# A change to a kernel

A Trainium2 kernel in raw Bass for eight cores. Each change is traced through the code before it is run; then its result is given, and at the end why.

## The inputs

From the reference program:

~~~python
D_MODEL = 1024
BATCH = 8
SEQ = 2048
DEPTH = 4
DEC_BATCH = 128
DEC_SEQ = 8
PAST_LEN = 16384
N_MIXERS = 3
N_A = (DEPTH + 2) // 3
N_B = (DEPTH + 1) // 3
N_C = DEPTH // 3
CONV_W = 3
CHUNK = 128
B_HEADS = 4
B_HEAD_DIM = D_MODEL // B_HEADS
POOL_WINDOWS = (2, 4, 8, 16)
POOL_GROUPS = len(POOL_WINDOWS)
POOL_GROUP_DIM = D_MODEL // POOL_GROUPS
POOL_STATE = max(POOL_WINDOWS) - 1
D_FF = 2816
EPS = 1e-6
def setup_inputs(seed: int = 0) -> dict:
    key = jax.random.key(seed)
    ks = jax.random.split(key, 24)
    nrm = lambda k, shape, s: jax.random.normal(k, shape, jnp.float32) * s
    D = D_MODEL
    return {
        "x_prompt": nrm(ks[0], (BATCH, SEQ, D), 1.0),
        "x_sample": nrm(ks[1], (DEC_BATCH, DEC_SEQ, D), 1.0),
        "state_shortconv": nrm(ks[2], (N_A, DEC_BATCH, CONV_W - 1, D), 1.0),
        "state_pool": nrm(ks[3], (N_C, DEC_BATCH, POOL_STATE, D), 1.0),
        "state_ffnconv": nrm(ks[4], (DEPTH, DEC_BATCH, CONV_W - 1, D_FF), 1.0),
        "g_mix": 1.0 + nrm(ks[5], (DEPTH, D), 0.05),
        "g_ffn": 1.0 + nrm(ks[6], (DEPTH, D), 0.05),
        "g_final": 1.0 + nrm(ks[7], (D,), 0.05),
        "a_w_in": nrm(ks[8], (N_A, D, 3 * D), D ** -0.5),
        "a_conv": nrm(ks[9], (N_A, CONV_W, D), CONV_W ** -0.5),
        "a_w_out": nrm(ks[10], (N_A, D, D), D ** -0.5),
        "b_w_in": nrm(ks[11], (N_B, D, 2 * D), D ** -0.5),
        "b_g_v": 1.0 + nrm(ks[12], (N_B, D), 0.05),
        "b_w_s": nrm(ks[13], (N_B, B_HEADS, CHUNK, CHUNK), CHUNK ** -0.5),
        "b_bias": 1.0 + nrm(ks[14], (N_B, B_HEADS, CHUNK), 0.1),
        "b_w_out": nrm(ks[15], (N_B, D, D), D ** -0.5),
        "c_w_group": nrm(ks[16], (N_C, POOL_GROUPS, POOL_GROUP_DIM, POOL_GROUP_DIM), POOL_GROUP_DIM ** -0.5),
        "c_scale": 1.0 + nrm(ks[17], (N_C, D), 0.1),
        "f_w_up": nrm(ks[18], (DEPTH, D, 2 * D_FF), D ** -0.5),
        "f_conv": nrm(ks[19], (DEPTH, CONV_W, D_FF), CONV_W ** -0.5),
        "f_conv_b": nrm(ks[20], (DEPTH, D_FF), 0.02),
        "f_w_down": nrm(ks[21], (DEPTH, D_FF, D), D_FF ** -0.5),
    }
~~~

## The kernel

This version passes the check below. Parts that the changes do not touch are left out, as marked.

~~~python
from contextlib import ExitStack
import numpy as np
import concourse.bass as bass
import concourse.mybir as mybir
from concourse.bass_utils import run_bass_kernel_spmd
F32 = mybir.dt.float32
BF16 = mybir.dt.bfloat16
ALU = mybir.AluOpType
AF = mybir.ActivationFunctionType
D = 1024
KC = 8
DFF = 2816
MC = 22
DEPTH = 4
EPS = 1e-6
SEQ = 2048
NSEQ = 16
DSEQ = 8
TP = 1024
T0 = TP + NSEQ * DSEQ
NCORES = 8
WIN = (2, 4, 8, 16)
PV_GM = 0
PV_GF = 32
PV_GFIN = 64
PV_AC = 72
PV_CS = 120
PV_FC = 128
PV_FB = 392
PV_N = 480
def _kp(w, cols):
    k = w.shape[0] // 128
    return np.ascontiguousarray(w[:, cols].reshape(k, 128, -1).transpose(1, 0, 2))
LANES = ((0, 512), (512, 512), (1024, 128))
RING = 132
NLOADSEM = 16
def load_plan():
    plan = []
    for i in range(DEPTH):
        kind = i % 3
        if kind == 0:
            plan += [("ain", i, jc, 24) for jc in range(KC)]
            plan += [("out", i, q, 16) for q in range(4)]
        elif kind == 1:
            plan += [("bv", i, h, 32) for h in range(2)]
            plan += [("bu", i, q, 16) for q in range(4)]
            plan += [("out", i, q, 16) for q in range(4)]
        else:
            plan.append(("cg", i, 0, 16))
        plan += [("up", i, m, 16) for m in range(MC)]
        plan += [("dn", i, mo, 22) for mo in range(KC)]
    return plan
def pack_stream(inp):
    parts = []
    for kind, i, x, _ in load_plan():
# ... lines 56 to 73 left out
    return np.concatenate(parts, axis=1)
class Piece:
    __slots__ = ("kind", "key", "eng", "us", "info", "after", "left", "nexts", "rank", "takes", "gives",
                 "signals", "start", "end", "ready", "load", "order", "frees", "late")
    def __init__(self, kind, key, eng, us, rank, info):
        self.kind, self.key, self.eng, self.us, self.rank, self.info = kind, key, eng, us, rank, info
        self.after, self.nexts, self.late = [], [], []
        self.takes = self.gives = self.load = None
        self.signals = ()
        self.frees, self.order = False, None
        self.start = self.end = self.ready = 0.0
class Order:
    def __init__(self):
        self.pieces = []
        self.by = {}
        self.nth = {}
        self.loads = load_plan()
        self.first_load = {(k, i, x): j for j, (k, i, x, _) in enumerate(self.loads)}
    def add(self, kind, key, eng, us, after=(), rank=5, takes=None, gives=None, signals=(), load=None, late=(), **info):
        p = Piece(kind, key, eng, us, rank, info)
        p.takes, p.gives, p.signals, p.load = takes, gives, signals, load
        p.after = [a for a in after if a is not None]
        p.late = list(late)
        self.pieces.append(p)
        self.by[(kind,) + key] = p
        return p
    def lanes(self):
        mm = (0.2158, 0.2158, 0.0558)
        self.tail = [None, None, None]
        self.kept = {}
        for pi in range(2):
            for t in range(3 if pi == 0 else 2):
                self.lane(pi, t, mm[t])
    def pe(self, kind, key, us, t, **kw):
        p = self.add(kind, key, "pe", us, rank=(1, 3, 2)[t], t=t, **kw)
        if self.tail[t] is not None:
            p.after.append(self.tail[t])
        self.tail[t] = p
        return p
    def cost(self, t, wide, narrow):
        return wide if t < 2 else narrow
    def lane(self, pi, t, mm):
        sq = []
        for c in range(KC):
            ld = self.add("xin", (pi, c, t), "sp", self.cost(t, 0.8, 0.25),
                          after=[self.by.get(("yst", pi - 1, c, t))], rank=t, signals=(f"xin{c}_{t}",), pi=pi, c=c, t=t)
            sq.append(ld)
        self.squares(pi, "m0", t, sq)
        for i in range(DEPTH):
            kind = i % 3
            name = f"m{i}"
            if kind == 0:
                h = self.norm(pi, name, t, PV_GM + i * 8, "h")
                inner = self.conv(pi, i, t, "ain", KC, h, mm)
                res = self.outs(pi, i, t, "out", inner, mm, KC)
            elif kind == 1:
                h = self.norm(pi, name, t, PV_GM + i * 8, "h")
                inner = self.spatial(pi, i, t, h, mm)
                res = self.outs(pi, i, t, "out", inner, mm, KC)
            else:
                h = self.norm(pi, name, t, PV_GM + i * 8, "pool")
                res = self.groups(pi, i, t, h, mm)
            self.squares(pi, f"f{i}", t, res)
            h = self.norm(pi, f"f{i}", t, PV_GF + i * 8, "h")
            inner = self.conv(pi, i, t, "up", MC, h, mm)
            res = self.outs(pi, i, t, "dn", inner, mm, MC)
            self.squares(pi, f"m{i + 1}", t, res)
        self.norm(pi, f"m{DEPTH}", t, PV_GFIN, "y")
    def squares(self, pi, name, t, src):
        key = (pi, name, t)
        both = self.by.get(("res", pi, 2, "cg", 7, t)) if name == "f2" else None
        last = None
        for c in range(KC):
            s = self.add("sq", key + (c,), "act", self.cost(t, 0.55, 0.23), after=[src[c]], rank=1 if c == 7 else 4,
                         takes="sq" if 0 < c < 7 else None, signals=("sq",), c=c, t=t, name=name, pi=pi,
                         src=src[c].kind, skey=src[c].key)
            if c == 0:
                last = s
            elif c < 7:
                last = self.add("acc", key + (c,), "dve", self.cost(t, 0.75, 0.35), after=[last, s, both if c == 6 else None],
                                rank=3 if c == 6 else 4, gives=s, signals=("acc",), c=c, t=t, pi=pi, name=name)
        self.add("stat", key, "pe", self.cost(t, 0.43, 0.12), after=[last, s], rank=0, takes="st",
                 signals=("grp",), t=t)
    def norm(self, pi, name, t, goff, where):
        key = (pi, name, t)
        rs = self.add("rsq", key, "act", self.cost(t, 3.9, 3.2), after=[self.by[("stat",) + key]], rank=0,
                      gives=self.by[("stat",) + key], signals=("ln", "rs"), t=t)
        out = []
        before = None
        for c in range(KC):
            if where == "pool":
                hin = self.add("phin", (pi, t, c), "act", 0.2, after=[self.by.get(("phout",) + self.before_lane(pi, t) + (c,))],
                               rank=2, takes="hf", signals=("phin",), pi=pi, t=t, c=c)
                g = c // 2
                us = self.cost(t, 2.9 if g else 2.3, 1.0 + 0.35 * (g + 1))
                p = self.add("pool", (pi, t, c), "dve", us, after=[rs, hin, before], rank=4, signals=("nrm",),
                             key3=key, pi=pi, t=t, c=c, goff=goff)
                self.add("phout", (pi, t, c), "act", 0.2, after=[p], rank=2, gives=hin, signals=("phout",), pi=pi, t=t, c=c)
            else:
                p = self.add("nrm", key + (c,), "dve", self.cost(t, 0.75, 0.35), after=[rs, before],
                             rank=4, signals=("nrm",), where=where, c=c, t=t, goff=goff, pi=pi)
                if where == "y":
                    self.add("yst", (pi, c, t), "sp", 2.0, after=[p], rank=t, signals=(f"yst{c}_{t}",), pi=pi, c=c, t=t)
            before = p
            out.append(p)
        return out
    def before_lane(self, pi, t):
        if t == 2:
            return (None, 2)
        return (pi, 0) if t == 1 else (pi - 1, 1)
    def conv(self, pi, i, t, kind, count, h, mm):
        inner = []
        for m in range(count):
# ... lines 187 to 257 left out
    def outs(self, pi, i, t, kind, inner, mm, nk):
        res = []
        cuts = ((0, 8),) if nk == KC else ((0, 8), (8, 15), (15, 22))
        for mo in range(KC):
# ... lines 262 to 269 left out
                    first = g
                g.info["first"] = first
            g.frees = kind == "dn" or mo % 2 == 1
            res.append(self.add("res", key, "dve", self.cost(t, 0.7, 0.3), after=[g], rank=1 if mo == 7 else 3, gives=first,
                                signals=("res",), t=t, mo=mo, scale=None, grp=first, last=g))
        return res
    def groups(self, pi, i, t, d, mm):
        res = []
        for c in range(KC):
            key = (pi, i, "cg", c, t)
            g = self.pe("cg", key, 2 * mm, after=[d[c | 1]], takes="O", signals=("grp",),
                        load=(pi, self.first_load["cg", i, 0]), t=t, c=c, pi=pi)
            g.frees = c == 7
            res.append(self.add("res", key, "dve", self.cost(t, 0.75, 0.35), after=[g], rank=1 if c == 7 else 3, gives=g,
                                signals=("res",), t=t, mo=c, scale=PV_CS + c, grp=g, last=g))
        return res
    def arrange(self):
        pools = {"E": [0, 1], "L": [2, 3, 4], "O": [5, 6], "st": [7], "gt": [0, 1, 2], "sq": [0, 1], "hf": [0, 1]}
# ... lines 288 to 290 left out
        self.nloads = 2 * npass
# ... lines 292 to 299 left out
                if p.frees:
                    users[p.load] += 1
        self.at_tile, pos = [], 0
        for j in range(self.nloads):
            n = self.loads[j % npass][3]
            if pos + n > RING:
                pos = 0
            self.at_tile.append(pos)
            pos += n
        self.load_after = [None] * self.nloads
        used_up = [None] * self.nloads
        nextload, oldest = 0, 0
        dma_free = 3.0
        engines = {k: 0.0 for k in ("pe", "act", "dve", "sp")}
        waiting = {k: [] for k in engines}
        self.order = {k: [] for k in engines}
        running = []
        now = 0.0
        for p in self.pieces:
            if p.left == 0:
                waiting[p.eng].append(p)
        left = len(self.pieces)
        def shares_room(a, b):
            na, nb = self.loads[a % npass][3], self.loads[b % npass][3]
            return self.at_tile[a] < self.at_tile[b] + nb and self.at_tile[b] < self.at_tile[a] + na
        while left:
# ... lines 326 to 334 left out
            for eng in engines:
                if engines[eng] > now + 1e-9:
                    continue
                best = None
                for p in waiting[eng]:
                    if p.ready > now + 1e-9:
                        continue
# ... lines 342 to 344 left out
                        continue
                    if p.takes is not None and not any(f[0] <= now + 1e-9 for f in free[p.takes]):
                        continue
                    rank = (p.rank, p.ready)
                    if best is None or rank < best[0]:
                        best = (rank, p)
                if best is None:
                    continue
                p = best[1]
                waiting[eng].remove(p)
                if p.takes is not None:
                    f = min(free[p.takes])
                    free[p.takes].remove(f)
                    held[p] = (p.takes, f[1])
                    p.info["place"], p.info["before"] = f[1], f[2]
                p.start, p.end = now, max([now + p.us] + [q.end + 0.3 for q in p.late])
                p.order = len(self.order[eng])
                self.order[eng].append(p)
                engines[eng] = p.end
                running.append(p)
            ahead = [e for e in engines.values() if e > now + 1e-9]
            ahead += [p.end for p in running if p.end > now + 1e-9]
            for eng in engines:
                for p in waiting[eng]:
                    if p.ready > now + 1e-9:
                        ahead.append(p.ready)
                    if p.load is not None and landed[p.load] is not None and landed[p.load] > now + 1e-9:
                        ahead.append(landed[p.load])
                    if p.takes is not None:
                        ahead += [f[0] for f in free[p.takes] if f[0] > now + 1e-9]
            assert ahead, ("stuck", now, left, [(p.kind, p.key) for e in waiting for p in waiting[e]][:12])
            now = min(ahead)
            done = [p for p in running if p.end <= now + 1e-9]
            running = [p for p in running if p.end > now + 1e-9]
            for p in done:
# ... lines 380 to 388 left out
                for q in p.nexts:
                    q.left -= 1
                    q.ready = max(q.ready, p.end + (0.0 if q.eng == p.eng else 0.1))
                    if q.left == 0:
                        waiting[q.eng].append(q)
        self.span = now
        for eng, order in self.order.items():
# ... lines 396 to 400 left out
    def count(self, ev, kind, *key):
        return self.nth[ev, kind, key]
    def of(self, p, ev):
        return self.nth[ev, p.kind, p.key]
def fm(v):
    n = v.shape[-1] // 128
    a = v.reshape(v.shape[:-1] + (n, 128))
    return np.moveaxis(a, -1, 0)
def pack_pvec(inp):
    pv = np.zeros((128, PV_N), np.float32)
    pv[:, PV_GM:PV_GM + 32] = fm(inp["g_mix"]).reshape(128, 32)
    pv[:, PV_GF:PV_GF + 32] = fm(inp["g_ffn"]).reshape(128, 32)
    pv[:, PV_GFIN:PV_GFIN + 8] = fm(inp["g_final"]).reshape(128, 8)
    pv[:, PV_AC:PV_AC + 48] = fm(inp["a_conv"]).reshape(128, 48)
    pv[:, PV_CS:PV_CS + 8] = fm(inp["c_scale"]).reshape(128, 8)
    pv[:, PV_FC:PV_FC + 264] = fm(inp["f_conv"]).reshape(128, 264)
    pv[:, PV_FB:PV_FB + 88] = fm(inp["f_conv_b"]).reshape(128, 88)
    return pv
def pack_pbc(inp):
    pb = np.zeros((128, 2048), np.float32)
    pb[:, 0:1024] = np.broadcast_to(inp["b_g_v"][0][None, :], (128, 1024))
    bias = inp["b_bias"][0]
    pb[:, 1024:1536] = np.broadcast_to(bias.reshape(1, 512), (128, 512))
    bs = np.tile(bias[:, 0:8], (1, 16))
    pb[:, 1536:2048] = np.broadcast_to(bs.reshape(1, 512), (128, 512))
    return pb
FREES = {"vcp": "vcp", "gmul": "gmul", "amul": "mul", "head": "hout", "umul": "mul", "vn": "vn", "sb": "sb",
         "bmul": "mul", "res": "res", "rsq": "ln", "acc": "acc", "phout": "phout"}
class Waits:
    def __init__(self, eng, sems):
        self.eng = eng
        self.sems = sems
        self.seen = {}
    def wait_ge(self, name, value):
        if value > self.seen.get(name, 0):
            self.eng.wait_ge(self.sems[name], value)
            self.seen[name] = value
def build_nc(ncols):
    nc = bass.Bass("TRN2", target_bir_lowering=False)
    def din(name, shape):
        return nc.dram_tensor(name, list(shape), F32, kind="ExternalInput").ap()
    def dout(name, shape):
        return nc.dram_tensor(name, list(shape), F32, kind="ExternalOutput").ap()
# ... lines 444 to 446 left out
    st_f = din("st_f", (128, DEPTH, MC, 34))
    st_p = din("st_p", (128, KC, 255))
    pvec = din("pvec", (128, PV_N))
    pbc = din("pbc", (128, 2048))
# ... lines 451 to 457 left out
    O = Order()
    O.lanes()
    O.arrange()
    of, by = O.of, O.by
    loads = O.loads
    npass = len(loads)
    with ExitStack() as es:
        def sb(name, shape, dt=F32):
            return es.enter_context(nc.sbuf_tensor(name, list(shape), dt))
        X = sb("X", (128, KC, T0))
        H = sb("H", (128, KC, T0), BF16)
        IN = [sb(f"IN{t}", (128, MC * n), BF16) for t, (_, n) in enumerate(LANES)]
        WR = sb("WR", (128, RING * 128), BF16)
        G = [sb(f"G{r}", (128, 514)) for r in range(3)]
        T = [sb(f"T{r}", (128, 512)) for r in range(3)]
        SQ = [sb(f"SQ{r}", (128, 512)) for r in range(2)]
        ACC = sb("ACC", (128, T0))
        RS = sb("RS", (128, T0))
        POOLSC = sb("POOLSC", (128, 1936))
        STA = sb("STA", (128, 2, KC, 34))
        STF = sb("STF", (128, DEPTH, MC, 34))
        STP = sb("STP", (128, KC, 255))
        PV = sb("PV", (128, PV_N))
        PBC = sb("PBC", (128, 1536))
        VNF = sb("VNF", (128, D))
        ONES = sb("ONES", (128, 128), BF16)
        CORR = sb("CORR", (128, 4, 16))
        IOT = sb("IOT", (128, 16))
        WMT = sb("WMT", (128, 4, 128), BF16)
        WMTS = sb("WMTS", (128, 4, 128), BF16)
        SS = sb("SS", (128, 9, 4))
        EPSB = sb("EPSB", (128, 1))
        WIN0 = sb("WIN0", (128, 1))
        JUNK = sb("JUNK", (128, 2, 512), BF16)
        PS = es.enter_context(nc.psum_tensor("PS", [128, 8, 512], F32))
        INNER = [IN[t][:, :].rearrange("p (m t) -> p m t", m=MC) for t in range(3)]
        VN = [IN[t][:, 8 * n:16 * n].rearrange("p (n f) -> p n f", f=D) for t, (_, n) in enumerate(LANES)]
        WMF = IN[1][:, 4096:5120].bitcast(F32).rearrange("p (h t) -> p h t", h=4)
        WMSF = IN[1][:, 5120:6144].bitcast(F32).rearrange("p (h t) -> p h t", h=4)
        HFR = [POOLSC[:, 528 * r:528 * (r + 1)] for r in range(2)]
        HFS = [POOLSC[:, 528 * r + 1:528 * r + 369].rearrange("p (s t) -> p s t", s=NSEQ) for r in range(2)]
        WSUM = POOLSC[:, 1056:1568]
        WSUMS = [POOLSC[:, o:o + 368].rearrange("p (s t) -> p s t", s=NSEQ) for o in (1056, 1568)]
        GVB = PBC[:, 0:1024]
        BB = PBC[:, 1024:1536].rearrange("p (h t) -> p h t", h=4)
# ... lines 503 to 536 left out
        S = {n: es.enter_context(nc.semaphore(f"s_{n}")) for n in names}
        block = es.enter_context(nc.Block())
        def pvc(off):
            return PV[:, off:off + 1]
        def sample(ap):
            return ap.rearrange("p (s t) -> p s t", t=DSEQ)
        def place_free(w, p):
            q = p.info["before"]
            if q is not None:
                w.wait_ge(FREES[q.kind], of(q, FREES[q.kind]))
        def kept_before(w, p, conv):
            d = p.info
            pi, t = O.before_lane(d["pi"], d["t"])
            q = by.get(("hout", pi, d["i"], conv, d["m"], t))
            w.wait_ge("d_sta" if conv == "ain" else "d_stf", 16)
            if q is not None:
                w.wait_ge("hout", of(q, "hout"))
        def chunk_normed(w, pi, name, t, c):
            p = by.get(("nrm", pi, name, t, c))
            w.wait_ge("nrm", of(p, "nrm"))
        def pe_program(e):
            w = Waits(e, S)
            def weights(p, k):
                j = p.load
                w.wait_ge(f"w{j % NLOADSEM}", 16 * (j // NLOADSEM + 1))
                lo = O.at_tile[j] * 128
                return WR[:, lo:lo + loads[j % npass][3] * 128].rearrange("p (k n) -> p k n", k=k)
            for p in O.order["pe"]:
# ... lines 565 to 601 left out
                elif p.kind == "bv":
                    wv = weights(p, KC)
                    c0 = d["nt"] * 128
                    for k in range(KC):
                        chunk_normed(w, d["pi"], "m1", t, k)
                        ins = e.matmul(PS[:, d["place"], :], lhsT=H[:, k, c0:c0 + 128], rhs=wv[:, k, :],
                                       start=k == 0, stop=k == KC - 1)
                    ins.then_inc(S["grp"], 1)
                elif p.kind == "bs":
                    dc = d["dc"]
                    w.wait_ge("const", 5)
                    wm = WMT if t < 2 else WMTS
                    for a, nt in enumerate(d["tiles"]):
                        w.wait_ge("vn", O.count("vn", "vn", d["pi"], nt))
                        ins = e.matmul(PS[:, d["place"], a * 128:(a + 1) * 128], lhsT=VN[t][:, a, dc * 128:(dc + 1) * 128],
                                       rhs=wm[:, dc // 2, :], start=True, stop=True)
                    ins.then_inc(S["grp"], 1)
                elif p.kind == "cg":
                    c = d["c"]
                    g, eh = c // 2, c % 2
                    wv = weights(p, 8)
                    for ch in range(2):
                        w.wait_ge("nrm", O.count("nrm", "pool", d["pi"], t, 2 * g + ch))
                        ins = e.matmul(PS[:, d["place"], 0:n], lhsT=wv[:, 2 * g + ch, eh * 128:(eh + 1) * 128],
                                       rhs=H[:, 2 * g + ch, t0:t0 + n], start=ch == 0, stop=ch == 1)
                    ins.then_inc(S["grp"], 1)
        def act_program(e):
            w = Waits(e, S)
            for p in O.order["act"]:
# ... lines 631 to 634 left out
                    place_free(w, p)
                if p.kind == "sq":
                    c = d["c"]
                    if d["src"] == "xin":
                        w.wait_ge(f"xin{c}_{t}", 16 * (d["pi"] + 1))
                    else:
                        w.wait_ge("res", O.count("res", "res", *d["skey"]))
                    if c == 0:
                        dst = ACC[:, t0:t0 + n]
                    elif c < 7:
                        dst = SQ[d["place"]][:, 0:n]
                    else:
                        dst = H[:, 7, t0:t0 + n]
                    e.activation(out=dst, in_=X[:, c, t0:t0 + n], func=AF.Square).then_inc(S["sq"], 1)
                elif p.kind == "rsq":
                    rs = RS[:, t0:t0 + n]
                    st = by[("stat",) + p.key]
                    w.wait_ge("const", 2)
                    w.wait_ge("grp", of(st, "grp"))
                    e.activation(out=rs, in_=PS[:, st.info["place"], 0:n], func=AF.Ln, bias=EPSB[:, 0:1],
                                 scale=1.0 / D).then_inc(S["ln"], 1)
                    w.wait_ge("ln", of(p, "ln"))
                    e.activation(out=rs, in_=rs, func=AF.Exp, scale=-0.5).then_inc(S["rs"], 1)
                elif p.kind == "head":
                    i, m, g = d["i"], d["m"], d["place"]
# ... lines 660 to 666 left out
                    else:
                        kept = st[:, 2:34].rearrange("p (s t) -> p s t", t=2)
                        gs = G[g][:, 0:160].rearrange("p (s t) -> p s t", t=10)
                        halo, body, src, new = gs[:, :, 0:2], gs[:, :, 2:10], sample(bank), sample(bank)[:, :, 6:8]
                    e.copy(out=halo, in_=kept).then_inc(S["hin"], 1)
                    w.wait_ge("grp", of(grp, "grp"))
                    e.copy(out=body, in_=src)
                    e.activation(out=T[g][:, 0:n], in_=bank, func=AF.Identity, bias=pvc(PV_FB + i * 22 + m),
                                 scale=pvc(PV_FC + i * 66 + 44 + m)).then_inc(S["idn"], 1)
                    w.wait_ge("hin", of(p, "hin"))
                    e.copy(out=kept, in_=new).then_inc(S["hout"], 1)
                elif p.kind == "silu":
                    g = d["slot"].info["place"]
                    w.wait_ge("tap2", O.count("tap2", "taps", *p.key))
                    e.activation(out=T[g][:, 0:n], in_=T[g][:, 0:n], func=AF.Silu).then_inc(S["silu"], 1)
                elif p.kind == "vcp":
                    g = d["place"]
# ... lines 684 to 748 left out
        def dve_program(e):
# ... lines 750 to 758 left out
            def stepped(ins):
                ins.then_inc(S["pstep"], 1)
                nstep[0] += 1
                w.wait_ge("pstep", nstep[0])
            def taps(p, g, w0, w1):
# ... lines 764 to 771 left out
                e.scalar_tensor_tensor(out=ta, in0=g1, scalar=w1, in1=ta, op0=ALU.mult,
                                       op1=ALU.add).then_inc(S["tap1"], 1)
                w.wait_ge("tap1", of(p, "tap1"))
                e.scalar_tensor_tensor(out=ta, in0=g0, scalar=w0, in1=ta, op0=ALU.mult,
                                       op1=ALU.add).then_inc(S["tap2"], 1)
            for p in O.order["dve"]:
# ... lines 778 to 782 left out
                if p.kind == "acc":
                    c = d["c"]
                    s = by[("sq",) + p.key]
                    w.wait_ge("sq", of(s, "sq"))
                    if c == 1:
                        w.wait_ge("sq", O.count("sq", "sq", *p.key[:3], 0))
                    else:
                        w.wait_ge("acc", O.count("acc", "acc", *p.key[:3], c - 1))
                    if c == 6 and d["name"] == "f2":
                        w.wait_ge("grp", O.count("grp", "cg", d["pi"], 2, "cg", 7, t))
                    acc = ACC[:, t0:t0 + n]
                    dst = acc if c < 6 else H[:, 6, t0:t0 + n]
                    e.tensor_tensor(out=dst, in0=acc, in1=SQ[s.info["place"]][:, 0:n], op=ALU.add).then_inc(S["acc"], 1)
                elif p.kind == "nrm":
                    c = d["c"]
                    x = X[:, c, t0:t0 + n]
                    w.wait_ge("rs", O.count("rs", "rsq", *p.key[:3]))
                    dst = H[:, c, t0:t0 + n] if d["where"] == "h" else x
                    e.scalar_tensor_tensor(out=dst, in0=x, scalar=pvc(d["goff"] + c), in1=RS[:, t0:t0 + n],
                                           op0=ALU.mult, op1=ALU.mult).then_inc(S["nrm"], 1)
                elif p.kind == "pool":
                    c = d["c"]
# ... lines 805 to 807 left out
                    x, rs, h = X[:, c, t0:t0 + n], RS[:, t0:t0 + n], H[:, c, t0:t0 + n]
                    w.wait_ge("phin", O.count("phin", "phin", *p.key))
                    w.wait_ge("rs", O.count("rs", "rsq", *d["key3"]))
                    w.wait_ge("corr", 2)
                    if t < 2:
# ... lines 813 to 827 left out
                    else:
# ... lines 829 to 837 left out
                        ins = e.scalar_tensor_tensor(out=sample(h), in0=cur[:, :, 15:23], scalar=1.0 / win,
                                                     in1=hf[:, :, 15:23], op0=ALU.mult, op1=ALU.subtract)
                    ins.then_inc(S["nrm"], 1)
                elif p.kind == "res":
                    x = X[:, d["mo"], t0:t0 + n]
                    bank = PS[:, d["grp"].info["place"], 0:n]
                    w.wait_ge("grp", of(d["last"], "grp"))
                    if d["scale"] is None:
                        ins = e.tensor_tensor(out=x, in0=bank, in1=x, op=ALU.add)
                    else:
                        ins = e.scalar_tensor_tensor(out=x, in0=bank, scalar=pvc(d["scale"]), in1=x,
                                                     op0=ALU.mult, op1=ALU.add)
                    ins.then_inc(S["res"], 1)
                elif p.kind == "gmul":
                    g = d["slot"].info["place"]
                    grp = by[("mm",) + p.key + (1,)]
                    bank = PS[:, grp.info["place"], 0:n]
                    w.wait_ge("grp", of(grp, "grp"))
                    w.wait_ge("vcp", of(d["slot"], "vcp"))
                    if t < 2:
                        ins = e.tensor_tensor(out=G[g][:, 2:514], in0=bank, in1=T[g][:, 0:n], op=ALU.mult)
                    else:
                        ins = e.tensor_tensor(out=G[g][:, 0:160].rearrange("p (s t) -> p s t", t=10)[:, :, 2:10],
                                              in0=sample(bank), in1=sample(T[g][:, 0:n]), op=ALU.mult)
                    ins.then_inc(S["gmul"], 1)
                elif p.kind == "amul":
                    g, m = d["slot"].info["place"], d["m"]
                    grp = by[("mm",) + p.key + (2,)]
                    off = PV_AC + d["i"] // 3 * 24 + m
                    w.wait_ge("idn", O.count("idn", "aid", *p.key))
                    taps(p, g, pvc(off), pvc(off + 8))
                    w.wait_ge("tap2", of(p, "tap2"))
                    w.wait_ge("grp", of(grp, "grp"))
                    e.tensor_tensor(out=INNER[t][:, m, :], in0=PS[:, grp.info["place"], 0:n], in1=T[g][:, 0:n],
                                    op=ALU.mult).then_inc(S["mul"], 1)
                elif p.kind == "taps":
                    off = PV_FC + d["i"] * 66 + d["m"]
                    w.wait_ge("idn", O.count("idn", "head", *p.key))
                    taps(p, d["slot"].info["place"], pvc(off), pvc(off + 22))
                elif p.kind == "umul":
# ... lines 878 to 913 left out
                elif p.kind == "bmul":
                    g, dc = d["slot"].info["place"], d["dc"]
                    grp = by[("mm",) + p.key + (0,)]
                    w.wait_ge("grp", of(grp, "grp"))
                    w.wait_ge("sb", of(d["slot"], "sb"))
                    e.tensor_tensor(out=INNER[t][:, dc, :], in0=PS[:, grp.info["place"], 0:n], in1=T[g][:, 0:n],
                                    op=ALU.mult).then_inc(S["mul"], 1)
        def pool_program(e):
            w = Waits(e, S)
            def load(j):
                a = loads[j % npass][3] * 128
                lo = O.at_tile[j] * 128
                src = sum(x[3] for x in loads[:j % npass]) * 128
                if O.load_after[j] is not None:
                    w.wait_ge("grp", of(O.load_after[j], "grp"))
                e.dma_start(out=WR[:, lo:lo + a].rearrange("p (a b) -> p a b", a=2),
                            in_=wstream[:, src:src + a].rearrange("p (a b) -> p a b", a=2)
                            ).then_inc(S[f"w{j % NLOADSEM}"], 16)
# ... lines 932 to 937 left out
            e.iota(IOT[:, :], [[1, 16]], base=1, channel_multiplier=0,
                   allow_small_or_imprecise_dtypes=True).then_inc(S["const"], 1)
            e.memset(HFR[0][:, 0:1], 0.0)
            e.memset(HFR[1][:, 0:1], 0.0).then_inc(S["const"], 1)
            w.wait_ge("d_wm", 16)
            e.affine_select(out=WMT[:, :, :], in_=WMF[:, :, :], pattern=[[0, 4], [1, 128]], compare_op=ALU.is_ge,
                            fill=0.0, base=0, channel_multiplier=-1)
            w.wait_ge("d_wms", 16 * NSEQ)
            e.affine_select(out=WMTS[:, :, :], in_=WMSF[:, :, :], pattern=[[0, 4], [1, 128]], compare_op=ALU.is_ge,
                            fill=0.0, base=0, channel_multiplier=-1).then_inc(S["const"], 1)
            for j in range(first, O.nloads):
                load(j)
        def sp_program(e):
            w = Waits(e, S)
            e.dma_start(out=PV[:, :], in_=pvec[:, :]).then_inc(S["d_pv"], 16)
            constants = opened = False
            for p in O.order["sp"]:
                d = p.info
                pi, c, t = d["pi"], d["c"], d["t"]
                t0, n = LANES[t]
                if not constants and t > 0:
                    constants = True
                    e.dma_start(out=STA[:, :, :, :], in_=st_a[:, :, :, :]).then_inc(S["d_sta"], 16)
                    e.dma_start(out=WMF, in_=wsT[:, :, :]).then_inc(S["d_wm"], 16)
                    w.wait_ge("blank", 1)
                    for s in range(NSEQ):
                        e.dma_start(out=WMSF[8 * s:8 * s + 8, :, 8 * s:8 * s + 8],
                                    in_=wsT[0:8, :, 0:8]).then_inc(S["d_wms"], 16)
                    e.dma_start(out=STF[:, :, :, :], in_=st_f[:, :, :, :]).then_inc(S["d_stf"], 16)
                    e.dma_start(out=PBC[:, :], in_=pbc[:, 0:1536]).then_inc(S["d_pbc"], 16)
                    e.dma_start(out=STP[:, :, :], in_=st_p[:, :, :]).then_inc(S["d_stp"], 16)
                if p.kind == "xin":
                    if pi > 0:
                        w.wait_ge(f"yst{c}_{t}", 16 * pi)
                    src = xT[:, c, pi * TP + t0:pi * TP + t0 + n] if t < 2 else xsT[:, c, :]
                    e.dma_start(out=X[:, c, t0:t0 + n], in_=src).then_inc(S[f"xin{c}_{t}"], 16)
                else:
                    if not opened:
                        opened = True
                        w.wait_ge("vn", O.count("vn", "vn", 0, 8))
                        e.dma_start(out=o_cv[:, :], in_=VNF[:, :]).then_inc(S["d_cv"], 16)
                    col = pi * TP + t0 if t < 2 else SEQ
                    w.wait_ge("nrm", O.count("nrm", "nrm", pi, f"m{DEPTH}", t, c))
                    e.dma_start(out=yT[:, c, col:col + n], in_=X[:, c, t0:t0 + n]).then_inc(S[f"yst{c}_{t}"], 16)
            w.wait_ge("hout", max(v for (ev, _, _), v in O.nth.items() if ev == "hout"))
            w.wait_ge("phout", max(v for (ev, _, _), v in O.nth.items() if ev == "phout"))
            e.dma_start(out=o_a[:, :, :, :], in_=STA[:, :, :, :]).then_inc(S["d_oa"], 16)
            e.dma_start(out=o_f[:, :, :, :], in_=STF[:, :, :, :]).then_inc(S["d_of"], 16)
            e.dma_start(out=o_p[:, :, :], in_=STP[:, :, :]).then_inc(S["d_op"], 16)
            for name in ("d_cv", "d_oa", "d_of", "d_op"):
                w.wait_ge(name, 16)
            for c in range(KC):
                for t in range(3):
                    w.wait_ge(f"yst{c}_{t}", 32 if t < 2 else 16)
        block.tensor(pe_program)
        block.scalar(act_program)
# ... lines 994 to 997 left out
_NC_CACHE = {}
def kernel(**inp):
# ... lines 1000 to 1002 left out
    pbc = pack_pbc(inp)
# ... lines 1004 to 1025 left out
    res = run_bass_kernel_spmd(nc, in_maps, core_ids=list(range(NCORES)))
    B = NCORES
# ... lines 1028 to 1036 left out
    def unfm(a):
        a = np.moveaxis(a, 0, -1)
        a = np.swapaxes(a, -3, -2)
        return a.reshape(a.shape[:-2] + (-1,))
# ... lines 1041 to 1048 left out
        of = unfm(r["o_f"])
# ... lines 1050 to 1057 left out
~~~

## The check

Each version is built for the chip and then run in the instruction-level simulator with its race detector on. The run must end, and the outputs must be finite and agree with the reference within bounds. A version can fail by a data race, a semaphore race, a deadlock, NaN or inf, wrong values, a read of memory that it has not written, or a refusal by the build. The simulator fills memory that was never written with NaN and refuses most reads of bytes that still belong to an earlier tile.

## Change 1, to the kernel above

~~~diff
--- before.py
+++ after.py
@@ -34,6 +34,9 @@
 LANES = ((0, 512), (512, 512), (1024, 128))
 RING = 132
 NLOADSEM = 16
+LEAD = 64
+SLAG = 48
+SPASS = 1
 def load_plan():
     plan = []
     for i in range(DEPTH):
@@ -74,13 +77,13 @@
     return np.concatenate(parts, axis=1)
 class Piece:
     __slots__ = ("kind", "key", "eng", "us", "info", "after", "left", "nexts", "rank", "takes", "gives",
-                 "signals", "start", "end", "ready", "load", "order", "frees", "late")
+                 "signals", "start", "end", "ready", "load", "order", "frees", "late", "lands")
     def __init__(self, kind, key, eng, us, rank, info):
         self.kind, self.key, self.eng, self.us, self.rank, self.info = kind, key, eng, us, rank, info
         self.after, self.nexts, self.late = [], [], []
         self.takes = self.gives = self.load = None
         self.signals = ()
-        self.frees, self.order = False, None
+        self.frees, self.order, self.lands = False, None, 0.0
         self.start = self.end = self.ready = 0.0
 class Order:
     def __init__(self):
@@ -89,11 +92,12 @@
         self.nth = {}
         self.loads = load_plan()
         self.first_load = {(k, i, x): j for j, (k, i, x, _) in enumerate(self.loads)}
-    def add(self, kind, key, eng, us, after=(), rank=5, takes=None, gives=None, signals=(), load=None, late=(), **info):
+    def add(self, kind, key, eng, us, after=(), rank=5, takes=None, gives=None, signals=(), load=None, late=(), lands=0.0, **info):
         p = Piece(kind, key, eng, us, rank, info)
         p.takes, p.gives, p.signals, p.load = takes, gives, signals, load
         p.after = [a for a in after if a is not None]
         p.late = list(late)
+        p.lands = lands
         self.pieces.append(p)
         self.by[(kind,) + key] = p
         return p
@@ -102,7 +106,7 @@
         self.tail = [None, None, None]
         self.kept = {}
         for pi in range(2):
-            for t in range(3 if pi == 0 else 2):
+            for t in range(3 if pi == SPASS else 2):
                 self.lane(pi, t, mm[t])
     def pe(self, kind, key, us, t, **kw):
         p = self.add(kind, key, "pe", us, rank=(1, 3, 2)[t], t=t, **kw)
@@ -115,8 +119,10 @@
     def lane(self, pi, t, mm):
         sq = []
         for c in range(KC):
-            ld = self.add("xin", (pi, c, t), "sp", self.cost(t, 0.8, 0.25),
-                          after=[self.by.get(("yst", pi - 1, c, t))], rank=t, signals=(f"xin{c}_{t}",), pi=pi, c=c, t=t)
+            last = self.by.get(("ogrp", 0, DEPTH - 1, "dn", KC - 1, t, 15)) if pi else None
+            kept = [self.by["phout", 0, u, KC - 1] for u in range(3) if ("phout", 0, u, KC - 1) in self.by] if pi and c == 7 else []
+            ld = self.add("xin", (pi, c, t), "sp", 0.45, lands=self.cost(t, 4.0, 2.5), after=[last] + kept, rank=t,
+                          signals=(f"xin{c}_{t}",), pi=pi, c=c, t=t, last=last, kept=kept)
             sq.append(ld)
         self.squares(pi, "m0", t, sq)
         for i in range(DEPTH):
@@ -162,7 +168,7 @@
         before = None
         for c in range(KC):
             if where == "pool":
-                hin = self.add("phin", (pi, t, c), "act", 0.2, after=[self.by.get(("phout",) + self.before_lane(pi, t) + (c,))],
+                hin = self.add("phin", (pi, t, c), "act", 0.2, after=[self.by["stat", pi, name, t], self.by.get(("phout",) + self.before_lane(pi, t) + (c,))],
                                rank=2, takes="hf", signals=("phin",), pi=pi, t=t, c=c)
                 g = c // 2
                 us = self.cost(t, 2.9 if g else 2.3, 1.0 + 0.35 * (g + 1))
@@ -173,7 +179,7 @@
                 p = self.add("nrm", key + (c,), "dve", self.cost(t, 0.75, 0.35), after=[rs, before],
                              rank=4, signals=("nrm",), where=where, c=c, t=t, goff=goff, pi=pi)
                 if where == "y":
-                    self.add("yst", (pi, c, t), "sp", 2.0, after=[p], rank=t, signals=(f"yst{c}_{t}",), pi=pi, c=c, t=t)
+                    self.add("yst", (pi, c, t), "sp", 0.45, lands=4.0, after=[p], rank=t, signals=(f"yst{c}_{t}",), pi=pi, c=c, t=t)
             before = p
             out.append(p)
         return out
@@ -270,8 +276,9 @@
                     first = g
                 g.info["first"] = first
             g.frees = kind == "dn" or mo % 2 == 1
-            res.append(self.add("res", key, "dve", self.cost(t, 0.7, 0.3), after=[g], rank=1 if mo == 7 else 3, gives=first,
-                                signals=("res",), t=t, mo=mo, scale=None, grp=first, last=g))
+            res.append(self.add("res", key, "dve", self.cost(t, 0.7, 0.3),
+                                after=[g, self.by.get(("yst", 0, mo, t)) if pi and i == 0 else None], rank=1 if mo == 7 else 3, gives=first,
+                                signals=("res",), t=t, mo=mo, scale=None, grp=first, last=g, pi=pi, i=i))
         return res
     def groups(self, pi, i, t, d, mm):
         res = []
@@ -281,7 +288,7 @@
                         load=(pi, self.first_load["cg", i, 0]), t=t, c=c, pi=pi)
             g.frees = c == 7
             res.append(self.add("res", key, "dve", self.cost(t, 0.75, 0.35), after=[g], rank=1 if c == 7 else 3, gives=g,
-                                signals=("res",), t=t, mo=c, scale=PV_CS + c, grp=g, last=g))
+                                signals=("res",), t=t, mo=c, scale=PV_CS + c, grp=g, last=g, pi=pi, i=i))
         return res
     def arrange(self):
         pools = {"E": [0, 1], "L": [2, 3, 4], "O": [5, 6], "st": [7], "gt": [0, 1, 2], "sq": [0, 1], "hf": [0, 1]}
@@ -300,10 +307,13 @@
                 if p.frees:
                     users[p.load] += 1
         self.at_tile, pos = [], 0
+        self.position = [0]
+        at = [0, 0, 0 if SPASS == 0 else sum(x[3] for x in self.loads)]
         for j in range(self.nloads):
             n = self.loads[j % npass][3]
             if pos + n > RING:
                 pos = 0
+            self.position.append(self.position[-1] + n)
             self.at_tile.append(pos)
             pos += n
         self.load_after = [None] * self.nloads
@@ -335,6 +345,7 @@
             for eng in engines:
                 if engines[eng] > now + 1e-9:
                     continue
+                turn = (1 if at[0] - at[1] < LEAD else 3, 2, 1.5 if max(at[:2]) - at[2] > SLAG else 4)
                 best = None
                 for p in waiting[eng]:
                     if p.ready > now + 1e-9:
@@ -345,7 +356,7 @@
                         continue
                     if p.takes is not None and not any(f[0] <= now + 1e-9 for f in free[p.takes]):
                         continue
-                    rank = (p.rank, p.ready)
+                    rank = (turn[p.info["t"]] if p.load is not None else p.rank, p.ready)
                     if best is None or rank < best[0]:
                         best = (rank, p)
                 if best is None:
@@ -357,10 +368,12 @@
                     free[p.takes].remove(f)
                     held[p] = (p.takes, f[1])
                     p.info["place"], p.info["before"] = f[1], f[2]
-                p.start, p.end = now, max([now + p.us] + [q.end + 0.3 for q in p.late])
+                p.start, p.end = now, max([now + p.us + p.lands] + [q.end + 0.3 for q in p.late])
+                if p.load is not None:
+                    at[p.info["t"]] = self.position[p.load]
                 p.order = len(self.order[eng])
                 self.order[eng].append(p)
-                engines[eng] = p.end
+                engines[eng] = p.end - p.lands
                 running.append(p)
             ahead = [e for e in engines.values() if e > now + 1e-9]
             ahead += [p.end for p in running if p.end > now + 1e-9]
@@ -540,6 +553,13 @@
             return PV[:, off:off + 1]
         def sample(ap):
             return ap.rearrange("p (s t) -> p s t", t=DSEQ)
+        def rows_in(pi, t, c):
+            t0, n = LANES[t]
+            if pi == 0 or t == 2:
+                return X[:, c, t0:t0 + n]
+            if c == 7:
+                return HFR[t][:, 16:528]
+            return IN[t][:, (8 + 2 * c) * n:(10 + 2 * c) * n].bitcast(F32)
         def place_free(w, p):
             q = p.info["before"]
             if q is not None:
@@ -635,8 +655,10 @@
                     place_free(w, p)
                 if p.kind == "sq":
                     c = d["c"]
+                    src = X[:, c, t0:t0 + n]
                     if d["src"] == "xin":
-                        w.wait_ge(f"xin{c}_{t}", 16 * (d["pi"] + 1))
+                        src = rows_in(d["pi"], t, c)
+                        w.wait_ge(f"xin{c}_{t}", 16 * d["pi"] + 16 if t < 2 else 16)
                     else:
                         w.wait_ge("res", O.count("res", "res", *d["skey"]))
                     if c == 0:
@@ -645,7 +667,7 @@
                         dst = SQ[d["place"]][:, 0:n]
                     else:
                         dst = H[:, 7, t0:t0 + n]
-                    e.activation(out=dst, in_=X[:, c, t0:t0 + n], func=AF.Square).then_inc(S["sq"], 1)
+                    e.activation(out=dst, in_=src, func=AF.Square).then_inc(S["sq"], 1)
                 elif p.kind == "rsq":
                     rs = RS[:, t0:t0 + n]
                     st = by[("stat",) + p.key]
@@ -798,6 +820,8 @@
                     x = X[:, c, t0:t0 + n]
                     w.wait_ge("rs", O.count("rs", "rsq", *p.key[:3]))
                     dst = H[:, c, t0:t0 + n] if d["where"] == "h" else x
+                    if p.key[1] == "m0":
+                        x = rows_in(d["pi"], t, c)
                     e.scalar_tensor_tensor(out=dst, in0=x, scalar=pvc(d["goff"] + c), in1=RS[:, t0:t0 + n],
                                            op0=ALU.mult, op1=ALU.mult).then_inc(S["nrm"], 1)
                 elif p.kind == "pool":
@@ -843,7 +867,10 @@
                     bank = PS[:, d["grp"].info["place"], 0:n]
                     w.wait_ge("grp", of(d["last"], "grp"))
                     if d["scale"] is None:
-                        ins = e.tensor_tensor(out=x, in0=bank, in1=x, op=ALU.add)
+                        old = rows_in(d["pi"], t, d["mo"]) if p.key[1:3] == (0, "out") else x
+                        if d["pi"] and t < 2:
+                            w.wait_ge(f"yst{d['mo']}_{t}", 16)
+                        ins = e.tensor_tensor(out=x, in0=bank, in1=old, op=ALU.add)
                     else:
                         ins = e.scalar_tensor_tensor(out=x, in0=bank, scalar=pvc(d["scale"]), in1=x,
                                                      op0=ALU.mult, op1=ALU.add)
@@ -939,42 +966,47 @@
                    allow_small_or_imprecise_dtypes=True).then_inc(S["const"], 1)
             e.memset(HFR[0][:, 0:1], 0.0)
             e.memset(HFR[1][:, 0:1], 0.0).then_inc(S["const"], 1)
+            for j in range(first, first + 12):
+                load(j)
             w.wait_ge("d_wm", 16)
             e.affine_select(out=WMT[:, :, :], in_=WMF[:, :, :], pattern=[[0, 4], [1, 128]], compare_op=ALU.is_ge,
                             fill=0.0, base=0, channel_multiplier=-1)
             w.wait_ge("d_wms", 16 * NSEQ)
             e.affine_select(out=WMTS[:, :, :], in_=WMSF[:, :, :], pattern=[[0, 4], [1, 128]], compare_op=ALU.is_ge,
                             fill=0.0, base=0, channel_multiplier=-1).then_inc(S["const"], 1)
-            for j in range(first, O.nloads):
+            for j in range(first + 12, O.nloads):
                 load(j)
         def sp_program(e):
             w = Waits(e, S)
             e.dma_start(out=PV[:, :], in_=pvec[:, :]).then_inc(S["d_pv"], 16)
-            constants = opened = False
+            seen = opened = False
             for p in O.order["sp"]:
                 d = p.info
                 pi, c, t = d["pi"], d["c"], d["t"]
                 t0, n = LANES[t]
-                if not constants and t > 0:
-                    constants = True
+                if t == 1 and not seen:
+                    seen = True
                     e.dma_start(out=STA[:, :, :, :], in_=st_a[:, :, :, :]).then_inc(S["d_sta"], 16)
+                if not opened and (pi > 0 or p.kind == "yst" or (t == 2 and c == 7)):
+                    opened = True
+                    e.dma_start(out=STF[:, :, :, :], in_=st_f[:, :, :, :]).then_inc(S["d_stf"], 16)
+                    e.dma_start(out=PBC[:, :], in_=pbc[:, 0:1536]).then_inc(S["d_pbc"], 16)
                     e.dma_start(out=WMF, in_=wsT[:, :, :]).then_inc(S["d_wm"], 16)
+                    e.dma_start(out=STP[:, :, :], in_=st_p[:, :, :]).then_inc(S["d_stp"], 16)
                     w.wait_ge("blank", 1)
                     for s in range(NSEQ):
                         e.dma_start(out=WMSF[8 * s:8 * s + 8, :, 8 * s:8 * s + 8],
                                     in_=wsT[0:8, :, 0:8]).then_inc(S["d_wms"], 16)
-                    e.dma_start(out=STF[:, :, :, :], in_=st_f[:, :, :, :]).then_inc(S["d_stf"], 16)
-                    e.dma_start(out=PBC[:, :], in_=pbc[:, 0:1536]).then_inc(S["d_pbc"], 16)
-                    e.dma_start(out=STP[:, :, :], in_=st_p[:, :, :]).then_inc(S["d_stp"], 16)
                 if p.kind == "xin":
-                    if pi > 0:
-                        w.wait_ge(f"yst{c}_{t}", 16 * pi)
+                    if pi > 0 and t < 2:
+                        w.wait_ge("grp", of(d["last"], "grp"))
+                        for q in d["kept"]:
+                            w.wait_ge("phout", of(q, "phout"))
                     src = xT[:, c, pi * TP + t0:pi * TP + t0 + n] if t < 2 else xsT[:, c, :]
-                    e.dma_start(out=X[:, c, t0:t0 + n], in_=src).then_inc(S[f"xin{c}_{t}"], 16)
+                    e.dma_start(out=rows_in(pi, t, c), in_=src).then_inc(S[f"xin{c}_{t}"], 16)
                 else:
-                    if not opened:
-                        opened = True
-                        w.wait_ge("vn", O.count("vn", "vn", 0, 8))
+                    if t == 2 and c == 0:
+                        w.wait_ge("vn", O.count("vn", "vn", SPASS, 8))
                         e.dma_start(out=o_cv[:, :], in_=VNF[:, :]).then_inc(S["d_cv"], 16)
                     col = pi * TP + t0 if t < 2 else SEQ
                     w.wait_ge("nrm", O.count("nrm", "nrm", pi, f"m{DEPTH}", t, c))
~~~

### Trace

1. Hunks, in order.
- Constants LEAD, SLAG and SPASS; `Piece.lands` and `add(lands=)`.
- `lanes`: lane 2 moves to pass 1.
- `xin`: `after` is now the last dn group of pass 0, plus phout for c=7.
- `phin` also follows stat. `yst` gets a 0.45 cost and lands 4.0.
- `res` follows `yst` in pass 1, layer 0.
- `arrange`: position, turn, and engine release before landing.
- `rows_in`: pass-1 input of lanes 0 and 1 goes to IN[t] or HFR[t]; `sq`, `nrm` and `res` read it there.
- Pool queue: 12 loads go ahead of the two affine_selects.
- SP: constants are issued later and waits are changed.

2. Does `rows_in` stay in bounds? c=0 gives IN[t] rows 8n:10n and c=6 gives 20n:22n of 22n. Bitcast makes each n floats: 512. HFR[t][:, 16:528] is 512 wide in a 528 slice. Column 0, the zero, is untouched. Shapes and bounds close.

3. Are IN rows 8 to 21 free when `xin` lands? Their last readers are the pass-0 layer-3 dn matmuls. SP does `w.wait_ge("grp", of(d["last"], "grp"))` on mo=7, cut 15, and TensorE matmuls complete in program order, as the Trainium skill states on its TensorE page. The key's spelling sits in left-out `outs` lines. In pass 1, `ain` writes INNER rows 0 to 7 only. Rows 8 and up are next written by `up`, whose matmuls need nrm f0, whose squares wait for every `res` of layer 0. Closed.

4. Is HFR[t] free? SP waits phout (0,0,7) and (0,1,7) before c=7. In pass 1, a phin of another lane could take slot 1 while lane 1 still needs its chunk 7. Layer 2 needs dn weights of layer 1, and the 132-tile ring recycles only after all lanes have used layer-0 `up`, which for lane 1 follows its layer-0 `res`. Closed.

5. X during the pass-0 store: `res` waits `yst{mo}_{t}` at 16 before its first pass-1 write. `nrm` m0 writes H, not X. The second `yst` increment follows that `res`, so 16 has one meaning. `xin` waits 32 for t<2 and 16 for lane 2, which loads once; the final yst waits of 32 and 16 match.

6. SP constants: with lane 2 in pass 1, does `opened` come too late? After the sixteen pass-0 `xin` pieces the next piece is yst or pi>0, and the block stands before that piece's waits. STF, PBC, WMF and STP are therefore issued at once; only WMSF waits on `blank`. No cycle there.

7. Pool: 12 more loads now precede the affine_selects. `first` is in a left-out line; the ring gives 5 loads of 24 in 120 tiles. Taking 5, loads 5 to 16 are ain 5-7, out 0-3, up 0-4. Load 16 sits at tiles 80-96 and waits on out groups of lanes 0 and 1, layer 0, which need no WMT. WMF lies in IN[1] rows 8 to 11, written by `up` m=8 to 11, loads 20 to 23, issued after the selects. No deadlock appears.

8. What did the old `xin` wait on `yst` also order? It put pass-1 squares of lane t after every final `nrm` of lane t. The per-lane buffers are ACC, H[6], H[7] and RS. The new wait covers only the dn group, which precedes the m4 norm.

9. ACC and H. Take T as the end of the last dn group, lane 0. `xin` lands from about T+4.6 (0.1+0.45+4.0). The m4 chain is res 7, sq 7, stat, then rsq at about T+2.1 to T+6.0. If rsq precedes sq(1,m0,0) on ACT, its stat wait covers the m4 reads of ACC, H[6] and H[7]. On this schedule they are ordered.

10. RS. Readers: `nrm` (0,m4,0,c), `in1=RS[:, t0:t0 + n]`, for c=0 to 7. Next writer: rsq (1,m0,0), `e.activation(out=rs, in_=PS[...], func=AF.Ln`, after `w.wait_ge("grp", of(st, "grp"))`. That stat waits acc c=6 and sq 7 of (1,m0). Does acc 6 come after nrm 7 on DVE? Neither `after` list connects them.

11. Run the scheduler from E, the end of the m4 rsq.
- ACT: sq 0 ends E+0.55 and sq 1 E+1.1, so acc 1 is ready at E+1.2.
- DVE: nrm 0 runs E+0.1 to 0.85, nrm 1 to 1.6. Now acc 1 (ready 1.2) beats nrm 2 (ready 1.6), both rank 4.
- They alternate: acc 1, nrm 2, acc 2, nrm 3, acc 3, nrm 4, acc 4, nrm 5, acc 5, ending E+8.35.
- acc 6 has `rank=3` and goes ahead of nrm 6, ending near E+9.1. nrm 6 and nrm 7 follow, to E+10.6.

12. stat has rank 0 and takes 0.43, so with PE free rsq starts near E+9.75, while nrm 6 or nrm 7 still reads RS[:, 0:512]. The Ln write and those reads are on ACT and DVE, which only semaphores order. The printed waits are `const` and `grp`; `grp` reaches DVE only up to acc 6. A busy PE would delay the Ln but add no wait on nrm 7. Lane 1 has the same pattern.

13. Could a left-out line close it? Lines 631 to 634 of `act_program` are not printed; the visible tail is `place_free`, which for rsq concerns taken slots, and rsq takes none. Parts of `arrange` are also left out, and another lane's DVE signal could order it by chance. The printed `after` lists give no edge.

14. Weighing: the relocated input rows, X, weights and constants are guarded. RS is not: the next pass's rsq may overwrite it while the final norm of pass 0 still reads it. The forecast is a data race on RS between ACT and DVE, with wrong y values as its consequence. The left-out scheduling lines leave some doubt.

Verdict before the run: it fails with a data race (chance of passing: 27 in 100).

### Result

The version failed with a data race.

~~~text
RaceCondition: Single-core race (core 0)
READ(RS) without proper synchronization with prior op WRITE(RS) which is Activation instruction #1289, but this READ is only synchronized with Activation instructions through #1286.
Prior Instruction I-19234 : ACT Activation out=[dt.float32@RS_set:[[1152, 128], [1, 512]]] in=[dt.float32@RS_set:[[1152, 128], [1, 512]], 0, -0.5, 0] func=ActivationFunctionType.Exp  update:S[s_rs]++1
Current Instruction I-25409 : DVE TensorScalarPtr out=[dt.float32@X_set+6912:[[9216, 128], [1, 512]]] in=[dt.float32@X_set+6912:[[9216, 128], [1, 512]], dt.float32@PV_set+70:[[480, 128], [1, 1]], dt.float32@RS_set:[[1152, 128], [1, 512]]] op0=AluOpType.mult reverse0=False op1=AluOpType.mult reverse1=False apply_transpose=False is_tensor_scalar_addr=False is_scalar_tensor_tensor=True is_tensor_tensor_scan=False negate_second_output=False  update:S[s_nrm]++1
~~~

## Trying a fix

Steps 10 to 12 found it. `PV_set+70` is c=6 of the final norm and `X_set+6912` is 6 * 1152, lane 0: nrm (0, m4, 0, 6) reads RS unordered with ACT instruction #1289, the Exp of rsq (1, m0, 0). Step 9's order for ACC and H is likewise mended, since it rests only on scheduled times.

~~~diff
--- before.py
+++ after.py
@@ -151,5 +151,7 @@
         last = None
         for c in range(KC):
-            s = self.add("sq", key + (c,), "act", self.cost(t, 0.55, 0.23), after=[src[c]], rank=1 if c == 7 else 4,
+            s = self.add("sq", key + (c,), "act", self.cost(t, 0.55, 0.23),
+                         after=[src[c], self.by.get(("stat", pi - 1, f"m{DEPTH}", t)) if name == "m0" else None],
+                         rank=1 if c == 7 else 4,
                          takes="sq" if 0 < c < 7 else None, signals=("sq",), c=c, t=t, name=name, pi=pi,
                          src=src[c].kind, skey=src[c].key)
@@ -163,5 +165,6 @@
     def norm(self, pi, name, t, goff, where):
         key = (pi, name, t)
-        rs = self.add("rsq", key, "act", self.cost(t, 3.9, 3.2), after=[self.by[("stat",) + key]], rank=0,
+        final = self.by.get(("nrm", pi - 1, f"m{DEPTH}", t, KC - 1)) if name == "m0" else None
+        rs = self.add("rsq", key, "act", self.cost(t, 3.9, 3.2), after=[self.by[("stat",) + key], final], rank=0,
                       gives=self.by[("stat",) + key], signals=("ln", "rs"), t=t)
         out = []
@@ -659,4 +662,7 @@
                     if d["src"] == "xin":
                         src = rows_in(d["pi"], t, c)
+                        old = by.get(("stat", d["pi"] - 1, f"m{DEPTH}", t))
+                        if old is not None:
+                            w.wait_ge("grp", of(old, "grp"))
                         w.wait_ge(f"xin{c}_{t}", 16 * d["pi"] + 16 if t < 2 else 16)
                     else:
@@ -673,4 +679,8 @@
                     st = by[("stat",) + p.key]
                     w.wait_ge("const", 2)
+                    if p.key[1] == "m0":
+                        final = by.get(("nrm", p.key[0] - 1, f"m{DEPTH}", t, KC - 1))
+                        if final is not None:
+                            w.wait_ge("nrm", of(final, "nrm"))
                     w.wait_ge("grp", of(st, "grp"))
                     e.activation(out=rs, in_=PS[:, st.info["place"], 0:n], func=AF.Ln, bias=EPSB[:, 0:1],
~~~

The Ln now waits for nrm 7 of the previous pass, which follows all eight reads of RS on DVE; the squares wait for the old stat before touching ACC or H. Every new wait also has its edge in `after`, so the arranged orders stay free of cycles. The schedule shifts after pass 0, and a second race in HFR, IN or left-out sample code could still show. Chance of passing: 72 in 100.

The patched version passed the check.

The pass confirms the RS order on both lanes with the final norm; the patched version was not run on a chip. The patch cures the fault. It gives up running the pass-1 Ln beside the last final norms. The stat wait guards ACC and H, but squares 1 to 6 write SQ and also wait, which is more order than needed. The order of the pieces on ACT is fixed when the kernel is built, so if the final `rsq` stands before square 0 there, its own `grp` wait already orders the square after the old stat. No run tested that hunk alone, so its need is not proven.

## Why change 1 failed

The deciding rule is that a wait guards only what its signal follows. In the kernel that passed first, SP waited `yst{c}_{t}` before each pass-1 `xin`. That store had waited for `nrm` chunk c, so square c followed norm c, and rsq, which comes after all eight squares, followed all eight norms. The `grp` signal of the last dn group precedes those norms. The Trainium skill's architecture page says engines synchronise only through semaphores, so a chip could scale y by pass-1 statistics (not run).

The trace in hindsight. Steps 10 to 12 decided it: stat needs acc 6, not `nrm` 7. The times recount (acc 5 ends E+8.35, acc 6 E+9.1, `nrm` 7 E+10.6), though they assume DVE free of other work. The message settles that no unseen wait, step 13's doubt, orders the pair on lane 0. It does not settle lane 1, nor the schedule-based order of ACC and H there. The patched version orders them by waits, and its pass does not show whether ACC and H needed one.

Two details are false. Step 7, "WMF lies in IN[1] rows 8 to 11": 4096:5120 is rows 8 and 9, and WMSF holds 10 and 11. Step 8, "It put pass-1 squares of lane t after every final `nrm`": the old wait put square c only after `nrm` c, so of the squares only square 7 followed all eight norms, and rsq followed them through it, which does not alter the finding. Step 3 (key), step 7 (`first`) and step 13 rested on left-out lines.

To carry over. When a prefetch stops waiting for the previous pass's store, list every per-lane buffer that the store's wait also protected, here RS, and look for a wait, direct or through a chain of waits, that puts its next writer after its last reader, here the Ln on ACT after `nrm` 7 on DVE.
